# A change to a kernel

A Trainium2 kernel in Tile. Each change is traced through the code before it is run; then its result is given, and at the end why.

## The inputs

From the reference program:

~~~python
D_MODEL = 1024
BATCH = 1
SEQ = 256
DEPTH = 1
RET_HEADS = 4
RET_HEAD_DIM = D_MODEL // 2 // RET_HEADS
RET_WIDTH = RET_HEADS * RET_HEAD_DIM
RET_CHUNK = 128
DN_HEADS = 4
DN_HEAD_DIM = D_MODEL // 2 // DN_HEADS
DN_WIDTH = DN_HEADS * DN_HEAD_DIM
DN_CHUNK = 64
CONV_WIDTH = 4
ROPE_THETA = 10000.0
N_GROUPS = 4
EXPERTS_PER_GROUP = 8
N_EXPERTS = N_GROUPS * EXPERTS_PER_GROUP
TOP_K = 2
D_EXPERT = D_MODEL // 2
N_MOD = 6
NORM_EPS = 1e-6
IN_COLS = 4 * RET_WIDTH + 4 * DN_WIDTH + 2 * DN_HEADS
N_MIXERS = 4
EPS = 1e-6
POOL_WINDOWS = (2, 4, 8, 16)
POOL_GROUP = D_MODEL // len(POOL_WINDOWS)
S5_GROUP = 16
S5_GROUPS = D_MODEL // S5_GROUP
S5_STATE = 64
S5_DT_MIN = 1e-3
S5_DT_MAX = 1e-1
LRU_WIDTH = D_MODEL
LRU_BLOCKS = 4
LRU_BLOCK = LRU_WIDTH // LRU_BLOCKS
LRU_CONV = 4
LRU_C = 8.0
SB_HEADS = 16
SB_HEAD_DIM = D_MODEL // SB_HEADS
SB_Q_BLOCK = 128
FFN_HIDDEN = 2816
FFN_CONV = 3
_drawn_inputs = setup_inputs
def setup_inputs(seed=0):
    out = dict(first_inputs(seed))
    for name, value in second_inputs(seed + 1).items():
        if name != "x":
            out[name + "_2"] = value
    return out
def setup_inputs(seed=0):
    import zlib
    import numpy as np
    out = dict(_drawn_inputs(seed))
    spreads = {}
    factors = {'norm1_w': 3.449,
     'dn_norm_w': 4.595,
     'norm2_w': 3.37,
     'b_group': 23.52,
     'b_expert': 4.678,
     'final_norm_w': 102.77,
     'norm_mix_g_2': 74.585,
     'norm_ffn_g_2': 17.694,
     'pool_b_2': 123.33,
     'ffn_conv_b_2': 34.54}
    for name, (base, spread) in spreads.items():
        noise = np.random.default_rng([zlib.crc32(name.encode()), seed]).standard_normal(out[name].shape)
        drawn = base * np.exp(spread * noise) if base else spread * noise
        out[name] = __import__('jax').numpy.asarray(drawn.astype(out[name].dtype))
    for name, factor in factors.items():
        out[name] = (out[name] * factor).astype(out[name].dtype)
    return out
~~~

## The kernel

This version passes the check below. Parts that the changes do not touch are left out, as marked.

~~~python
import math
from contextlib import ExitStack
import numpy as np
import concourse.bass as bass
import concourse.tile as tile
from concourse import mybir
F32 = mybir.dt.float32
F32R = mybir.dt.float32r
I32 = mybir.dt.int32
U32 = mybir.dt.uint32
AF = mybir.ActivationFunctionType
ALU = mybir.AluOpType
# ... lines 13 to 15 left out
D = 1024
T = 256
NE = 32
SLOTS = 64
DE = 512
FH = 2816
DH = 128
EPS = 1e-6
# ... lines 24 to 30 left out
NSPLIT = 4
# ... lines 32 to 36 left out
NFS = 4
# ... lines 38 to 44 left out
ADA = {'L1': 's4 s5', 'L2': 'e4', 'L3': 's6', 'L4': 'e5', 'L5': 's7 e6', 'E': 'e7', 'F': 's10', 'G': 'e10', 'J': 's11', 'K': 'e11'}
# ... lines 46 to 49 left out
NPOOL = (0, 1)
SCRATCH = 1024
def _consts():
# ... lines 53 to 55 left out
    a["ident"] = np.eye(128, dtype=f)
    a["ones"] = np.ones((128, 128), f)
    a["ustrict"] = (j[:, None] < j[None, :]).astype(f)
    a["iota"] = np.broadcast_to(np.arange(65, dtype=f), (128, 65))
    a["eps"] = np.full((128, 1), EPS, f)
    inv = (f(10000.0) ** (-np.arange(0, DH, 2, dtype=f) / f(DH))).astype(f)
# ... lines 62 to 80 left out
    p_["dec"] = (dec * DH ** -0.5).astype(f).reshape(128, -1)
    band = np.zeros((128, 4, 3, 128))
    for g, w in enumerate(WINDOWS):
        s, t = np.arange(T)[:, None], np.arange(T)[None, :]
        b = ((s <= t) & (s > t - w)) / np.minimum(t + 1, w) - (s == t)
        band[:, g, 0] = b[:128, :128]
        band[:, g, 1] = b[:128, 128:]
        band[:, g, 2] = b[128:, 128:]
    p_["band"] = band.astype(f).reshape(128, -1)
    def pack(d):
        off, cols, n = {}, [], 0
        for k, v in d.items():
            off[k] = (n, n + v.shape[1])
            cols.append(np.ascontiguousarray(v, dtype=f))
            n += v.shape[1]
        return np.ascontiguousarray(np.concatenate(cols, 1)), off
# ... lines 97 to 103 stand in the diff
    SM_OFF[_k] = (_n, _n + _w)
    _n += _w
NSM = _n
def layout(inp):
    f = np.float32
    g = {k: np.asarray(v) for k, v in inp.items()}
    def colT(v):
        return np.ascontiguousarray(v.reshape(-1, 128).T)
    def tiles(w, n):
        k = w.shape[0] // 128
        return np.ascontiguousarray(w.reshape(k, 128, w.shape[1] // n, n).transpose(2, 1, 0, 3))
    def rep(v):
        return np.broadcast_to(np.asarray(v).reshape(1, -1), (128, v.size))
    o = {}
    o["x"] = np.ascontiguousarray(g["x"][0])
    o["pos"] = np.ascontiguousarray(g["positions"][0].reshape(2, 128).T)
    sm = {}
    sm["cT"] = colT(g["c"][0])
    sm["n1T"] = colT(g["norm1_w"][0])
    sm["n2T"] = colT(g["norm2_w"][0])
    sm["badaT"] = colT(g["b_ada"][0])
    sm["convw"] = g["conv_w"][0].T.reshape(12, 128, 4).transpose(1, 0, 2).reshape(128, 48)
    sm["alog"] = rep(np.concatenate([g["a_log"][0]] * 2))
    sm["dt"] = rep(np.concatenate([g["dt_bias"][0]] * 2))
    sm["dnw"] = rep(g["dn_norm_w"][0])
    sm["bge"] = rep(np.concatenate([g["b_group"][0], np.full(4, -NEG, f), g["b_expert"][0]]))
# ... lines 130 to 139 stand in the diff
    ab = np.zeros((D, 32), f)
    ab[:, :8] = w_in[:, 4096:]
    o["wab"] = np.ascontiguousarray(ab.reshape(8, 128, 32).transpose(1, 0, 2))
    wr = np.zeros((D, 64), f)
    wr[:, :4] = g["w_group"][0]
    wr[:, 8:40] = g["w_expert"][0]
    o["wr"] = np.ascontiguousarray(wr.reshape(8, 128, 64).transpose(1, 0, 2))
    o["w_out"] = tiles(g["w_out"][0], 512)
    o["w1"] = np.ascontiguousarray(g["w1"][0].reshape(NE, 8, 128, DE).transpose(0, 2, 1, 3))
    o["w3"] = np.ascontiguousarray(g["w3"][0].reshape(NE, 8, 128, DE).transpose(0, 2, 1, 3))
    o["w2"] = np.ascontiguousarray(g["w2"][0].reshape(NE, 4, 128, D).transpose(0, 2, 1, 3))
    o["pool_w"] = np.ascontiguousarray(g["pool_w_2"][0].reshape(4, 2, 128, 256).transpose(2, 0, 1, 3))
    fw = g["ffn_w_in_2"][0].reshape(8, 128, 2, 11, 256).transpose(3, 1, 0, 2, 4)
    o["ffn_w_in"] = np.ascontiguousarray(fw.reshape(11, 128, 8, 512))
    fo = g["ffn_w_out_2"][0].reshape(22, 128, D).transpose(1, 0, 2)
    o["ffn_w_out"] = np.ascontiguousarray(fo)
    o["ca"], o["cf"], o["cp"], o["cd"] = CA, CF, CP, CD
    return o
def build(ctx, tc, io, out, dbg=None):
    nc = tc.nc
    V, S, G, PE = nc.vector, nc.scalar, nc.gpsimd, nc.tensor
    per = ctx.enter_context(tc.tile_pool(name="per", bufs=1))
    rings = {q: ctx.enter_context(tc.tile_pool(name="ring" + q, bufs=RING_A)) for q in "ef"}
    rings["h"] = ctx.enter_context(tc.tile_pool(name="ringh", bufs=1))
    slots = []
    pp = ctx.enter_context(tc.tile_pool(name="pp", bufs=4, space=PSUM))
    ptag = ["pa"]
    def bank(tag=None):
        return pp.tile([128, 512], F32, name="ps", tag=tag or ptag[0])
    def wload(src, k, n, q=None):
        if q is None:
            q = slots.pop(0)
            slots.append(q)
# ... lines 173 to 176 left out
    def copy(dst, src):
        _alt[0] ^= 1
        if _alt[0]:
            V.tensor_copy(dst, src)
        else:
            S.activation(dst, src, AF.Copy)
    def affine(dst, src, a, b):
# ... lines 184 to 186 left out
        else:
            S.activation(dst, src, AF.Identity, scale=a, bias=b)
    def dump(name, ap):
        if dbg is not None and name in dbg:
            nc.gpsimd.dma_start(dbg[name], ap)
    sm = per.tile([128, NSM], F32, name="sm")
    nc.sync.dma_start(sm, io["small"])
    ca = per.tile([128, CA.shape[1]], F32, name="ca")
    def smv(k):
        a, b = SM_OFF[k]
        return sm[:, a:b]
    def cav(k):
        a, b = CA_OFF[k]
        return ca[:, a:b]
    ident = cav("ident")
    eps = cav("eps")
    x1 = per.tile([128, 2, D], F32, name="x1")
    g2b = per.tile([128, D], F32, name="g2b")
# ... lines 205 to 208 left out
    def rinv(dst, ss, dim):
        S.activation(dst, ss, AF.Sqrt, scale=1.0 / dim, bias=eps)
        V.reciprocal(dst, dst)
    def rsqrt(v, scale, bias):
        V.tensor_scalar(v, v, scale, bias, op0=ALU.mult, op1=ALU.add)
        G.tensor_tensor(v, v, mhalf.to_broadcast(list(v.shape)), op=ALU.pow)
    front = ExitStack()
    fl = front.enter_context(tc.tile_pool(name="frontl", bufs=1, side="right"))
# ... lines 217 to 220 left out
    def ft(shape, name, bufs=None, tag=None, dtype=F32):
        return fp.tile(shape, dtype, name=name, tag=tag or name, **({"bufs": bufs} if bufs else {}))
# ... lines 223 to 226 left out
    def t2(shape, name):
        if ptag[0] == "pa":
            return dp.tile(shape, F32, name=name, tag="t2a", bufs=N2)
        return fp.tile(shape, F32, name=name, tag="t2b", bufs=N2B)
    def split(pool, src, shape, nm, bufs, eng=None, tag=None, heng=None):
        hi = pool.tile(shape, F32R, name=nm + "h", tag=(tag or nm) + "h", bufs=bufs)
        lo = pool.tile(shape, F32R, name=nm + "l", tag=(tag or nm) + "l", bufs=bufs)
        if heng is None:
            S.activation(hi, src, AF.Copy)
        else:
            heng.tensor_copy(hi, src)
        (eng or V).tensor_tensor(lo, src, hi.bitcast(F32), op=ALU.subtract)
        return hi, lo
    def mm3(ps, ah, al, bh, bl, first, last):
        for n, (a, b) in enumerate(((ah, bh), (ah, bl), (al, bh))):
            PE.matmul(ps, lhsT=a, rhs=b, start=first and n == 0, stop=last and n == 2)
# ... lines 243 to 252 left out
    small = {"ca": (ca, io["ca"]), "pos": (pos, io["pos"]), "x": (x1, io["x"].rearrange("(t p) d -> p t d", p=128)),
             "wab": (wab, io["wab"]), "cf": (cf, io["cf"]), "wr": (wr, io["wr"]), "dec": (dect, io["cd"])}
    pairs = [(p, nm, g) for p in range(NE // 2) for nm in ("w1", "w3", "w2") for g in range(2)]
    wt = {}
    def expert_dma(key, room, pieces):
        p, nm, g = key
        k = 4 if nm == "w2" else 8
        wt[key] = room.rearrange("p a n -> p (a n)").rearrange("p (a n) -> p a n", a=k)
        for c in range(0, k, k // pieces):
            nc.sync.dma_start(wt[key][:, c:c + k // pieces], io[nm][2 * p + g][:, c:c + k // pieces])
    def loads(names):
        for i in names.split():
            if i in small:
                nc.sync.dma_start(*small[i])
            elif i[0] == "X":
                room = rings[i[1]].tile([128, 8, 512], F32, name="wt", tag="wt")
                expert_dma(pairs[len(slots)], room, 1)
                slots.append([i[1], room])
            else:
# ... lines 272 to 274 left out
                if part:
                    if n not in d:
                        d[n] = rings[i[-1]].tile([128, 8, 512], F32, name="wt", tag="wt")
                    k = slice(int(part[0]), int(part[1]))
                    nc.sync.dma_start(d[n][:, k], io[src][n][:, k])
                else:
                    d[n] = wload(io[src][n], 8, 512, i[-1])
    loads(LOADS)
    ea = ft([128, 2, 4], "ea")
    S.activation(ea, smv("alog").rearrange("p (t h) -> p t h", t=2), AF.Exp)
    silc = ft([128, 8], "silc")
    S.activation(silc, smv("cT"), AF.Silu)
    srep = fl.tile([128, 8, 32], F32, name="srep")
    G.memset(srep, 0.0)
    V.tensor_copy(srep[:, :, 0], silc)
    mhalf = ft([128, 1], "mhalf")
    G.memset(mhalf, -0.5)
    g1b = fl.tile([128, D], F32, name="g1b")
    modTf = modT.rearrange("p a b -> p (a b)")
    def ada_steps(j, rows, side):
        w = w_ada.pop(j)
        acc = fl.tile([128, 512], F32, name="acc", tag="acc", bufs=NACC)
        if rows:
            G.tensor_tensor(acc.rearrange("p (b c) -> p b c", b=4), ident[:, None, :].to_broadcast([128, 4, 128]),
                            smv("badaT")[:, 4 * j:4 * j + 4, None].to_broadcast([128, 4, 128]), op=ALU.mult)
        if j in ADA_ACT:
            for k in range(8):
                S.activation(w[:, k, :], w[:, k, :], AF.Copy, scale=silc[:, k:k + 1])
                if k % 2:
                    G.tensor_tensor(w[:, k, :], w[:, k, :], w[:, k - 1, :], op=ALU.add)
                    if k > 1:
                        G.tensor_tensor(w[:, k, :] if k < 7 or rows else acc, w[:, k, :], w[:, k - 2, :], op=ALU.add)
                    if k == 7 and rows:
                        G.tensor_tensor(acc, acc, w[:, k, :], op=ALU.add)
                yield
        elif side:
            for k in range(8):
                c = silc[:, k:k + 1]
                if k == 0 and not rows:
# ... lines 314 to 317 left out
        else:
            ps = bank("pa")
            for kk in range(2):
                for q in range(4):
                    PE.matmul(ps[32 * q:32 * q + 32, :], lhsT=srep[:, 2 * q + kk, :], rhs=w[:, 2 * q + kk, :],
# ... lines 323 to 330 left out
    def ada_sum(j, rows=False):
        for _ in ada_steps(j, rows, False):
            pass
    def ada_cols(j):
        acc = sums.pop(j)
        ps = bank("pa")
        if j in SIDE.values():
# ... lines 338 to 340 left out
            col = ps.rearrange("p (b c) -> p b c", c=64)[:, 0:4, 0]
        else:
# ... lines 343 to 345 left out
            col = ps[:, 0:4]
# ... lines 347 to 349 left out
        ps = bank("pa")
        PE.matmul(ps, lhsT=cav("ones"), rhs=acc, start=True, stop=True)
# ... lines 352 to 365 left out
        V.tensor_scalar(n, n, MAGIC, MAGIC, op0=ALU.add, op1=ALU.subtract)
# ... lines 367 to 376 left out
    sr = trig(0.0)
    cr = trig(0.25)
    S.activation(rsn[:, :, 1, :], sr, AF.Sin)
    for hf in range(2):
# ... lines 381 to 407 left out
    for i in range(2):
# ... lines 409 to 414 left out
        hi, lo = hs_[i]
        for k2 in range(2):
            ps = bank().rearrange("p (k t) -> p k t", k=2)
            for k in range(2):
                for t in range(2):
                    kk = 4 * i + 2 * k2 + k
                    PE.transpose(ps[:, k, 128 * t:128 * t + 128], xn[t][:, 128 * kk:128 * kk + 128], ident)
            for k in range(2):
                kk = 4 * i + 2 * k2 + k
# ... lines 424 to 431 left out
        for m in range(4) if KPOOL else ():
            wh, wl = split(fl, w_in[5][:, 4 * i:4 * i + 4, 128 * m:128 * m + 128], [128, 4, 128], "w", NFS,
# ... lines 434 to 436 left out
    def transposed(dst, src, a, b):
        for k2 in range(4):
# ... lines 439 to 442 left out
            for k in range(2):
                kk = 2 * k2 + k
# ... lines 445 to 459 left out
    def conv_silu(w, off, ps=None, first=()):
        first = list(first)
        if ps is None:
            ps = [bank("pb").rearrange("p (i t) -> p i t", i=2) for m in range(2)]
            for m in range(4):
                for k4 in range(2):
                    wh, wl = first.pop(0) if first else next(w)
# ... lines 467 to 476 left out
        for m in range(4):
            c = 4 * (off + m)
            for tap in range(3):
                sh = 3 - tap
# ... lines 481 to 486 left out
        ps = bank().rearrange("p (h c) -> p h c", h=4)
# ... lines 488 to 493 left out
        ps = bank()
# ... lines 495 to 509 left out
    for kk in range(2):
# ... lines 511 to 522 left out
    V.tensor_scalar(beta, beta, 1.0, None, op0=ALU.add)
# ... lines 524 to 530 left out
    V.tensor_scalar(z1, na, 2.0, None, op0=ALU.add)
    V.reciprocal(z1, z1)
    V.tensor_tensor(z1, z1, na, op=ALU.mult)
    z2 = ft([128, 2, 4], "z2")
    V.tensor_tensor(z2, z1, z1, op=ALU.mult)
# ... lines 536 to 539 left out
    V.scalar_tensor_tensor(lnu, lnu, 1.0, z1, op0=ALU.add, op1=ALU.mult)
    V.tensor_scalar(lnu, lnu, 2.0, None, op0=ALU.mult)
    V.scalar_tensor_tensor(xa, xa, 0.0, lnu, op0=ALU.max, op1=ALU.add)
# ... lines 543 to 558 left out
        ps = bank().rearrange("p (h c) -> p h c", h=4)
        PE.matmul(ps, lhsT=cav("ones"), rhs=gm, start=True, stop=True)
# ... lines 561 to 571 left out
    V.tensor_tensor(ak, ak, beta, op=ALU.mult)
# ... lines 573 to 586 left out
        ps = b4()
# ... lines 588 to 592 left out
    ps = to_nat(yk, 0)
# ... lines 594 to 606 left out
        ps = [sixteen() for t in range(2)]
# ... lines 608 to 625 left out
    ps = [bank().rearrange("p (h c) -> p h c", c=32) for t in range(2)]
# ... lines 627 to 635 left out
    ps = [bank().rearrange("p (h c) -> p h c", c=32) for t in range(2)]
# ... lines 637 to 645 left out
    ps = [bank().rearrange("p (h c) -> p h c", c=64) for t in range(2)]
# ... lines 647 to 653 left out
    ps = [bank().rearrange("p (h c) -> p h c", c=64) for t in range(2)]
# ... lines 655 to 659 left out
    ps = [bank().rearrange("p (h c) -> p h c", c=64) for t in range(2)]
# ... lines 661 to 671 left out
    G.tensor_tensor(vk, beta, rk, op=ALU.mult)
    vb = t4([128, 2, 4, DH], "vb")
    for t in range(2):
        ps = to_nat(yv, t)
        V.tensor_tensor(vb[:, t], ps, vk[:, t, :, None].to_broadcast([128, 4, DH]), op=ALU.mult)
    ada("E")
    ps = b4()
# ... lines 679 to 682 left out
    ps = b4()
# ... lines 684 to 689 left out
    ps = b4()
# ... lines 691 to 695 left out
    ps = b4()
# ... lines 697 to 709 left out
        ps = b4()
        for h in range(4):
            PE.matmul(ps[:, h, :], lhsT=ts(yq, h, t), rhs=ts(yk, h, t), start=True, stop=True)
        at = t2([128, 4, 128], "gm")
# ... lines 714 to 720 left out
    ps = b4()
    for h in range(4):
        PE.matmul(ps[:, h, :], lhsT=atT[:, 0, h, :], rhs=u0[:, h, :], start=True, stop=True)
    V.tensor_tensor(dno[:, 0], ps, rq[:, 0, :, None].to_broadcast([128, 4, DH]), op=ALU.mult)
    ps = b4()
# ... lines 726 to 728 left out
    V.tensor_tensor(oi, ps, qe[:, :, None].to_broadcast([128, 4, DH]), op=ALU.mult)
    ps = b4()
    for h in range(4):
        PE.matmul(ps[:, h, :], lhsT=atT[:, 1, h, :], rhs=v1[:, h, :], start=True, stop=True)
    V.tensor_tensor(dno[:, 1], ps, rq[:, 1, :, None].to_broadcast([128, 4, DH]), op=ALU.mult)
# ... lines 734 to 740 left out
    def nat_mm(w, xp, evac, at=None, halfway=None):
        ps = [bank("pb"), bank("pb")]
# ... lines 743 to 745 left out
        for k in range(8):
            if k == 4 and halfway:
                halfway()
            wh, wl = split(fl, w[:, k, :], [128, 512], "w", NFS, G if k in NPOOL else V)
            for t in range(2):
                if t and at == "o1" and k > 7 - NLATE:
                    late.append((k, wh, wl))
                else:
                    mm3(ps[t], xp(0, k, t), xp(1, k, t), wh, wl, k == 0, k == 7)
# ... lines 755 to 757 left out
        for t in range(2):
            for k, wh, wl in late if t else ():
                mm3(ps[t], xp(0, k, t), xp(1, k, t), wh, wl, k == 0, k == 7)
# ... lines 761 to 765 left out
    def rot_proj(j, nm):
        rT = l4([128, 4, T], nm)
        def ev(t, ps):
# ... lines 769 to 771 left out
            for a in range(2):
                V.tensor_tensor(r2[:, :, a, :], pv[:, :, 1 - a, :],
                                rsn[:, t, a, None, :].to_broadcast([128, 4, 64]), op=ALU.mult)
            V.tensor_tensor(r.rearrange("p h a c -> p h (a c)"), ps.rearrange("p (h c) -> p h c", h=4),
                            rcs[:, t].rearrange("p a c -> p (a c)")[:, None, :].to_broadcast([128, 4, 128]), op=ALU.mult)
            V.tensor_tensor(r, r, r2, op=ALU.add)
            p2 = bank("pa").rearrange("p (h c) -> p h c", h=4)
            for h in range(4):
                PE.transpose(p2[:, h, :], r[:, h].rearrange("p a c -> p (a c)"), ident)
            copy(rT[:, :, 128 * t:128 * t + 128], p2)
# ... lines 782 to 789 left out
    proj_nat(2, lambda t, ps: copy(rv[:, t].rearrange("p h c -> p (h c)"), ps))
# ... lines 791 to 793 left out
    for h in range(4):
        ps = bank("pa")
# ... lines 796 to 800 left out
    for t in range(2):
        ps = b4()
# ... lines 803 to 808 left out
        copy(reto[:, t], ps)
    dump("reto", reto)
    def headnorm(o, nm):
        sq = ft([128, 2, 4], nm)
        junk = t2([128, 512], "junk")
        for t in range(2):
            for h in range(4):
                S.activation(junk[:, 128 * h:128 * h + 128], o[:, t, h, :], AF.Square, accum_out=sq[:, t, h:h + 1])
        rsqrt(sq.rearrange("p t h -> p (t h)"), 1.0 / DH, EPS)
        return sq
    def gated(j, o, sq, w):
        def ev(t, ps):
            sg = t2([128, 4, DH], "sg")
            S.activation(sg, ps.rearrange("p (h c) -> p h c", h=4), AF.Silu)
            if w is not None:
                G.tensor_tensor(sg, sg, w[:, None, :].to_broadcast([128, 4, DH]), op=ALU.mult)
            V.tensor_tensor(o[:, t], o[:, t], sq[:, t, :, None].to_broadcast([128, 4, DH]), op=ALU.mult)
# ... lines 826 to 829 left out
    mix.append(gated(7, dno, headnorm(dno, "dsq"), smv("dnw")))
# ... lines 831 to 833 left out
    V.scalar_tensor_tensor(A2, modT[:, 4, :], 1.0, smv("n2T"), op0=ALU.add, op1=ALU.mult)
    B2 = modT[:, 3, :]
    wrB = t2([128, 8, 64], "wrB")
    G.tensor_tensor(wrB, wr, B2[:, :, None].to_broadcast([128, 8, 64]), op=ALU.mult)
    wrA = wr
    G.tensor_tensor(wrA, wr, A2[:, :, None].to_broadcast([128, 8, 64]), op=ALU.mult)
# ... lines 840 to 842 left out
    PE.matmul(psb_[:, :40], lhsT=cav("ones"), rhs=wrs[:, :40], start=True, stop=True)
    rbias = per.tile([128, 40], F32, name="rbias")
    V.tensor_tensor(rbias, psb_[:, :40], smv("bge"), op=ALU.add)
    ptag[0] = "pa"
    mh, ml = [], []
    for i in range(2):
        mh.append(fl.tile([128, 4, T], F32R, name="mh", tag="hh", bufs=2))
        ml.append(fl.tile([128, 4, T], F32R, name="ml", tag="hl", bufs=2))
        for t in range(2):
            ps = b4()
            for h in range(4):
                PE.transpose(ps[:, h, :], mix[i][:, t, 128 * h:128 * h + 128], ident)
            tc_ = slice(128 * t, 128 * t + 128)
            S.activation(mh[i][:, :, tc_], ps, AF.Copy)
            V.tensor_tensor(ml[i][:, :, tc_], ps, mh[i].bitcast(F32)[:, :, tc_], op=ALU.subtract)
# ... lines 858 to 864 left out
    for half in range(2):
        def ev(t, ps):
            tmp = fl.tile([128, 512], F32, name="xo", tag="xo", bufs=1)
            c = slice(512 * half, 512 * half + 512)
            V.tensor_tensor(tmp, ps, g1b[:, c], op=ALU.mult)
            V.tensor_tensor(x1[:, t, c], x1[:, t, c], tmp, op=ALU.add)
            S.activation(ps, x1[:, t, c], AF.Square, accum_out=ss2[:, t, half:half + 1])
            if half:
                logits(half, t)
        def logits(half, t):
            pt = b4()
            for k in range(4):
                PE.transpose(pt[:, k, :], x1[:, t, 512 * half + 128 * k:512 * half + 128 * k + 128], ident)
            xt = fl.tile([128, 4, 128], F32, name="xt", tag="acc", bufs=NACC)
            copy(xt, pt)
            if not half:
                psl.append(bank("pb"))
# ... lines 882 to 884 left out
    dump("x1", x1)
# ... lines 886 to 888 left out
    for (t, c), ps in res.items():
        PE.matmul(ps, lhsT=ident, rhs=x1[:, t, 512 * c:512 * c + 512], start=True, stop=False)
    xg = x1.rearrange("p t d -> p (t d)").rearrange("p (k s) -> p k s", k=8)
    tlws = ExitStack()
    tail_w = {}
    def load_tail():
        ringd.close()
        rings["c"] = ctx.enter_context(tc.tile_pool(name="ringc", bufs=RING_C, reuse_waits="tile"))
        slots[:] = [s for s in slots if s[0] in "efh"] + [["c", None] for i in range(RING_C)]
        tail_w["split"] = ctx.enter_context(tc.tile_pool(name="ffnw", bufs=1, reuse_waits="tile"))
        tlw = tlws.enter_context(tc.tile_pool(name="tailw", bufs=1, reuse_waits="tile"))
        def tw(shape, name):
            return tlw.tile(shape, F32, name=name)
# ... lines 902 to 916 stand in the diff
        return mp.tile(shape, dtype, name=name, tag=tag or name, **({"bufs": bufs} if bufs else {}))
    xh = mt([128, 2, D], "xh", dtype=F32R)
    xl = mt([128, 2, D], "xl", dtype=F32R)
    for t in range(2):
        V.tensor_tensor(ss2[:, t, 0:1], ss2[:, t, 0:1], ss2[:, t, 1:2], op=ALU.add)
    rinv(ss2[:, :, 0], ss2[:, :, 0], D)
    for t in range(2):
        S.activation(xh[:, t, :], x1[:, t, :], AF.Copy, scale=ss2[:, t, 0:1])
    hand = ExitStack()
    hand.enter_context(tc.manual_schedule(engines={ENG.DVE}))
    scratch, used = mt([128, 512], "router", tag="Yl"), [0]
    def sr(shape, name, dtype=F32):
        n = int(np.prod(shape[1:]))
        v = scratch[:, used[0]:used[0] + n]
        used[0] += n
        if dtype != F32:
            v = v.bitcast(dtype)
        return v.rearrange("p (a b) -> p a b", a=shape[1]) if len(shape) > 2 else v
    lg = sr([128, 2, 40], "lg")
# ... lines 936 to 938 left out
    io32 = cav("iota")[:, 0:32]
    mx = sr([128, 2, 8], "mx")
    gi = sr([128, 2, 8], "gi", dtype=U32)
    nmx = sr([128, 2], "nmx")
    pz = sr([128, 2], "pz")
    ge = sr([128, 2, 4], "ge")
# ... lines 945 to 948 left out
    for t in range(2):
        S.activation(ge[:, t, :], lg[:, t, 0:4], AF.Exp, bias=nmx[:, t:t + 1], accum_out=pz[:, t:t + 1])
    ohg = sr([128, 2, 4], "ohg")
    V.tensor_tensor(ohg, cav("iota")[:, None, 0:4].to_broadcast([128, 2, 4]), gi[:, :, 0:1].to_broadcast([128, 2, 4]),
                    op=ALU.not_equal)
    em = sr([128, 2, 32], "em")
    V.scalar_tensor_tensor(em.rearrange("p t (g e) -> p t g e", g=4), ohg[:, :, :, None].to_broadcast([128, 2, 4, 8]), -NEG,
                           lg[:, :, 8:40].rearrange("p t (g e) -> p t g e", g=4), op0=ALU.mult, op1=ALU.add)
    emx = sr([128, 2, 8], "emx")
    ei = sr([128, 2, 8], "ei", dtype=U32)
# ... lines 959 to 961 left out
    enm = sr([128, 2], "enm")
    V.tensor_scalar(enm, emx[:, :, 0], -1.0, None, op0=ALU.mult)
    ee = sr([128, 2, 8], "ee")
    ez = sr([128, 2], "ez")
    for t in range(2):
        S.activation(ee[:, t, :], emx[:, t, :], AF.Exp, bias=enm[:, t:t + 1], accum_out=ez[:, t:t + 1])
    oh = [sr([128, 2, 32], f"oh{i}") for i in range(2)]
    for i in range(2):
        V.tensor_tensor(oh[i], io32[:, None, :].to_broadcast([128, 2, 32]),
                        ei[:, :, i:i + 1].to_broadcast([128, 2, 32]), op=ALU.is_equal)
    M = sr([128, 2, 32], "M")
    V.tensor_tensor(M, oh[0], oh[1], op=ALU.add)
    psk = bank("pa")
    PE.matmul(psk[:, 0:32], lhsT=cav("ustrict"), rhs=M[:, 0, :], start=True, stop=True)
    PE.matmul(psk[:, 32:64], lhsT=cav("ustrict"), rhs=M[:, 1, :], start=True, stop=False)
    PE.matmul(psk[:, 32:64], lhsT=cav("ones"), rhs=M[:, 0, :], start=False, stop=True)
    psn = bank("pa")
    for t in range(2):
        PE.matmul(psn[:, 0:32], lhsT=cav("ones"), rhs=M[:, t, :], start=t == 0, stop=t == 1)
    V.scalar_tensor_tensor(ranks, psk[:, 0:64].rearrange("p (t e) -> p t e", t=2), 1.0, M, op0=ALU.add, op1=ALU.mult)
    def hits(q):
        OH = mt([128, 2, 4, SLOTS], "OH", dtype=F32R)
        V.tensor_tensor(OH, cav("iota")[:, None, None, 1:65].to_broadcast([128, 2, 4, SLOTS]),
                        ranks[:, :, 4 * q:4 * q + 4, None].to_broadcast([128, 2, 4, SLOTS]), op=ALU.is_equal)
        return OH
    OH = hits(0)
    big = sr([128, 1], "bigc")
    V.tensor_reduce(big, psn[:, 0:32], axis=AX.X, op=ALU.max)
    bigi = sr([128, 1], "bigi", dtype=I32)
    V.tensor_copy(bigi, big)
    for t in range(2):
        V.scalar_tensor_tensor(xl[:, t, :], x1[:, t, :], ss2[:, t, 0:1], xh.bitcast(F32)[:, t, :], op0=ALU.mult, op1=ALU.subtract)
    pg = sr([128, 2], "pg")
    V.reciprocal(pg, pz)
    V.reciprocal(ez, ez)
    pe = sr([128, 2, 2], "pe")
    V.tensor_tensor(pe, ee[:, :, 0:2], ez[:, :, None].to_broadcast([128, 2, 2]), op=ALU.mult)
    psum_ = sr([128, 2], "psum_")
    V.tensor_tensor(psum_, pe[:, :, 0], pe[:, :, 1], op=ALU.add)
    V.reciprocal(psum_, psum_)
    V.tensor_tensor(psum_, psum_, pg, op=ALU.mult)
    V.tensor_tensor(pe, pe, psum_[:, :, None].to_broadcast([128, 2, 2]), op=ALU.mult)
    for i in range(2):
        V.tensor_tensor(oh[i], oh[i], pe[:, :, i:i + 1].to_broadcast([128, 2, 32]), op=ALU.mult)
    V.tensor_tensor(gates, oh[0], oh[1], op=ALU.add)
# ... lines 1007 to 1009 left out
    def overflow():
            nmax = nc.values_load(bigi[0:1, 0:1], min_val=0, max_val=T)
            with tc.If(nmax > SLOTS):
                def h2T(k):
                    return xg[:, k, :]
                for k in range(8):
                    ps = bank()
                    for t in range(2):
                        for x in (xh, xl):
                            PE.matmul(ps[:, 128 * t:128 * t + 128], lhsT=x.bitcast(F32)[:, t, 128 * k:128 * k + 128], rhs=ident,
                                      start=x is xh, stop=x is xl)
                    affine(h2T(k), ps[:, :T], A2[:, k:k + 1], B2[:, k:k + 1])
                gov = mt([128, 2, NE], "gov")
# ... lines 1023 to 1035 stand in the diff
                        hs = mt([128, T], "hs", tag="Yh")
                        S.activation(hs, hps[0][:, :T], AF.Silu)
# ... lines 1038 to 1044 stand in the diff
                                PE.matmul(py, lhsT=hs[:, 128 * t:128 * t + 128], rhs=w2b, start=True, stop=True)
                                ty = mt([128, 512], "ty", tag="hidT")
                                V.scalar_tensor_tensor(ty, py, gcol[:, t:t + 1], g2b[:, cs], op0=ALU.mult, op1=ALU.mult)
                                PE.matmul(res[t, c], lhsT=ident, rhs=ty, start=False, stop=False)
                gather(0, OH)
    def gather(q, OH):
        for d4 in range(0, 8, 2 if q else 8):
            dn = range(d4, d4 + (2 if q else 8))
            ps = {d: bank("pa").rearrange("p (d s) -> p d s", d=2) for d in dn[::2]}
            for x in (xh, xl):
                for t, d in [(t, d) for t in range(2) for d in dn] if x is xh else [(t, d) for d in dn for t in range(2)]:
                    PE.matmul(ps[d - d % 2][:, d % 2, :], lhsT=x[:, t, 128 * d:128 * d + 128],
# ... lines 1057 to 1059 left out
    def slot_rows(p, OH):
        pt = bank("pa")
        oh = [OH.bitcast(F32)[:, t, 2 * (p % 2):2 * (p % 2) + 2].rearrange("p g s -> p (g s)") for t in range(2)]
        for t in range(2):
            PE.transpose(pt[:, 128 * t:128 * t + 128], oh[t], ident)
        for t in range(2):
            PE.matmul(pt[:, T:T + 2], lhsT=oh[t], rhs=gates[:, t, 2 * p:2 * p + 2], start=t == 0, stop=t == 1)
        oT = mt([128, T], "oT", bufs=2, dtype=F32R)
        copy(oT, pt[:, :T])
        gs = mt([128, 1], "gs", bufs=2)
# ... lines 1070 to 1074 left out
            for y in Y:
                PE.matmul(res[t, c], lhsT=oT[:, 128 * t:128 * t + 128], rhs=y, start=False, stop=False)
    slots[:] = [[q, None] for q in SLOTS_MOE] + slots
    def slot():
        s = slots.pop(0)
        slots.append(s)
        if s[1] is None:
            s[1] = rings[s[0]].tile([128, 8, 512], F32, name="wt", tag="wt")
        return s[1]
    last = NE // 2 - 1
    order = ExitStack()
    order.enter_context(tc.manual_schedule(engines={ENG.PE, ENG.SP}))
# ... lines 1087 to 1093 stand in the diff
        for nm in ("w1", "w3", "w2"):
            if p == NE // 2 - 1:
                k = 4 if nm == "w2" else 8
                for g in range(2):
                    wt[p, nm, g] = slot().rearrange("p a n -> p (a n)").rearrange("p (a n) -> p a n", a=k)
                for c in range(0, k, k // 4):
                    for g in range(2):
                        nc.sync.dma_start(wt[p, nm, g][:, c:c + k // 4], io[nm][2 * p + g][:, c:c + k // 4])
                continue
            for g in range(2):
                if (p, nm, g) not in wt:
                    expert_dma((p, nm, g), slot(), PIECES if pairs.index((p, nm, g)) in FINE else 1)
        if p == NE // 2 - 1:
            nc.sync.dma_start(tail_w["pw"], io["pool_w"])
            nc.sync.dma_start(tail_w["cp"], io["cp"])
        ph = []
        for nm in ("w1", "w3"):
            ps = bank("pa")
            for k in range(8):
                for g in range(2):
# ... lines 1114 to 1125 stand in the diff
        hidT = mt([128, 4, 128], "hidT")
        copy(hidT, ps)
        if p % 2 and p < last:
            OH = hits(p // 2 + 1)
            gather(p // 2 + 1, OH)
        if p < last:
            nxt = slot_rows(p + 1, OH)
        py = [bank("pa"), bank("pa")]
        for i in range(8):
            c, f = (i % 2, i // 2) if p == NE // 2 - 1 else (i // 4, i % 4)
            for g in range(2):
                PE.matmul(py[c][64 * g:64 * g + 64, :], lhsT=hidT[:, f, 64 * g:64 * g + 64],
                          rhs=wt[p, "w2", g][:, f, 512 * c:512 * c + 512], start=f == 0, stop=f == 3)
        Y = []
        for c in range(2):
            g2c = g2b[:, 512 * c:512 * c + 512]
            if p == last:
                Y.append(mt([128, 512], "Yf", tag="Yh" if c == 0 else "Yl"))
# ... lines 1144 to 1146 left out
            yh, yl = (mt([128, 512], "Y" + i, dtype=F32R) for i in "hl")
            S.activation(yh, py[c], AF.Copy)
            V.tensor_tensor(yl, py[c], yh.bitcast(F32), op=ALU.subtract)
# ... lines 1150 to 1154 left out
    S.activation(sqw, hid[:, 0:1], AF.Square)
    S.activation(sqw, sqw, AF.Sqrt)
    moe.close()
    slots[:] = [q for q, t in slots]
    tl = ctx.enter_context(tc.tile_pool(name="tail", bufs=1, side="right", reuse_waits="tile"))
    def tt(shape, name, bufs=None, tag=None, dtype=F32):
        return tl.tile(shape, dtype, name=name, tag=tag or name, **({"bufs": bufs} if bufs else {}))
    cp, pw, fwb, pbb = (tail_w[k] for k in ("cp", "pw", "fwb", "pbb"))
    band = cp.rearrange("p (g b c) -> p g b c", g=4, b=3)
    ffng = smv("ffngT")
    junk = tt([128, 512], "junk")
    sq = [tail_w["split"].tile([128, 512], F32R, name="sq", tag="wh", bufs=NSPLIT) for i in range(4)]
    s3 = tt([128, 2, 2], "s3")
    s4 = tt([128, 2, 2], "s4")
    s5 = tt([128, 2, 2], "s5")
# ... lines 1170 to 1177 stand in the diff
        S.activation(sq[2 * t], res[t, c], AF.Square, accum_out=s3[:, t, c:c + 1])
        V.tensor_tensor(v3[:, t, cs], res[t, c], fwb[:, cs], op=ALU.mult)
# ... lines 1180 to 1187 stand in the diff
        else:
            S.activation(sq[1], v3[:, t, cs], AF.Square, accum_out=s4[:, t, c:c + 1])
        if c:
            r3, r4 = s3[:, t, 0:1], s4[:, t, 0:1]
            V.tensor_tensor(r3, r3, s3[:, t, 1:2], op=ALU.add)
            V.scalar_tensor_tensor(r4, r3, EPS, r4, op0=ALU.mult, op1=ALU.add)
            V.tensor_scalar(r4, r4, 1.0 / D, EPS * EPS, op0=ALU.mult, op1=ALU.add)
            S.activation(s4[:, t, 1:2], s4[:, t, 1:2], AF.Sqrt, scale=1.0 / D, bias=r4)
            V.reciprocal(s4[:, t, 1:2], s4[:, t, 1:2])
            rinv(r3, r3, D)
    for t in range(2):
        for c in range(2):
            PE.matmul(res[t, c], lhsT=oT.bitcast(F32)[:, 128 * t:128 * t + 128], rhs=Y[c], start=False, stop=True)
            stats(t, c)
    ps4 = [[bank("pb") for hf in range(2)] for t in range(2)]
    zs = tt([128, 2, D], "zs")
    for t in range(2):
        tc_ = slice(128 * t, 128 * t + 128)
        for hf in range(2):
            ps = bank("pa")
            for k in range(4):
                dd = 4 * hf + k
# ... lines 1210 to 1223 stand in the diff
            for g in (2 * hf, 2 * hf + 1):
                for s_ in range(t + 1):
                    PE.matmul(ps[:, 256 * (g % 2):256 * (g % 2) + 256], lhsT=band[:, g, t + s_, :],
# ... lines 1227 to 1264 stand in the diff
    ptag[0] = "pa"
# ... lines 1266 to 1290 stand in the diff
        for f in range(n):
            fi = 4 * q + f
            hh, hl = hid_parts.pop(fi)
            wh, wl = split(tail_w["split"], w[:, f, :], [128, D], "w", NSPLIT, G)
            for t in range(2):
                tc_ = slice(128 * t, 128 * t + 128)
                for c in range(2):
                    cc = slice(512 * c, 512 * c + 512)
                    mm3(po[t][c], hh[:, tc_], hl[:, tc_], wh[:, cc], wl[:, cc], fi == 0, fi == 21)
    for j in range(11):
        up(j)
        if j >= 2 and j % 2 == 0:
            down(j // 2 - 1)
    down(5)
    for t in range(2):
        for c in range(2):
            xs = x1[:, t, 512 * c:512 * c + 512]
# ... lines 1308 to 1310 left out
def kernel(**inputs):
# ... lines 1312 to 1315 left out
    io = {k[3:]: nc.dram_tensor(k, a.shape, mybir.dt.from_np(a.dtype), kind="ExternalInput").ap() for k, a in arrays.items()}
    out = nc.dram_tensor("out_0", (T, D), F32, kind="ExternalOutput").ap()
    with tile.TileContext(nc) as tc, ExitStack() as ctx:
        build(ctx, tc, io, out)
    r = run_bass_kernel_spmd(nc, [arrays], core_ids=[0])
    return r.results[0]["out_0"].reshape(1, T, D)
~~~

## The check

Each version is built for the chip and then run in the instruction-level simulator with its race detector on. The run must end, and the outputs must be finite and agree with the reference within bounds. A version can fail by a data race, a semaphore race, a deadlock, NaN or inf, wrong values, a read of memory that it has not written, or a refusal by the build. The simulator fills memory that was never written with NaN and refuses most reads of bytes that still belong to an earlier tile. Tile gives a tile its slot at its first write; tiles of one tag take their slots in the order in which the code first writes them, while other ready work may be reordered; a deadlock over slots is found when the kernel is built. The race detector takes semaphore waits and drains, with what follows from them, as order. Queue order serves between TensorE's matmuls and transposes, except in the row-tile case below; on another engine it does not order a compute instruction's write after an earlier compute instruction's read, whatever the distance. It also counts as data races, when nothing orders them, two engines on one PSUM bank and 32-partition quadrant, reads included; two matmuls from different row tiles of one tiling mode into one bank and quadrant; and two Pool instructions in which different Q7 cores both read or both write the same 16 partitions, the cores being counted from each operand's start partition. A wait on an engine's compute instruction covers its earlier compute instructions. Most reads of SBUF or PSUM bytes last written under another tensor's name are refused, padding included.

## Change 1, to the kernel above

~~~diff
--- before.py
+++ after.py
@@ -97,7 +97,7 @@
     return pack(a), pack(f_), p_["band"], p_["dec"]
 (CA, CA_OFF), (CF, CF_OFF), CP, CD = _consts()
 SMALL = [("cT", 8), ("n1T", 8), ("n2T", 8), ("badaT", 48), ("convw", 48), ("alog", 8), ("dt", 8), ("dnw", 128),
-         ("bge", 40), ("fnT", 8), ("mixgT", 8), ("ffngT", 8), ("fconvw", 132), ("fconvb", 44)]
+         ("bge", 40), ("fnT", 8), ("mixgT", 8), ("ffngT", 8), ("pbT", 8), ("psT", 8), ("fconvw", 132), ("fconvb", 44)]
 SM_OFF = {}
 _n = 0
 for _k, _w in SMALL:
@@ -130,10 +130,11 @@
     sm["fnT"] = colT(g["final_norm_w"])
     sm["mixgT"] = colT(g["norm_mix_g_2"][0])
     sm["ffngT"] = colT(g["norm_ffn_g_2"][0])
+    sm["pbT"] = colT(g["pool_b_2"][0])
+    sm["psT"] = colT(g["pool_scale_2"][0])
     sm["fconvw"] = g["ffn_conv_w_2"][0].T.reshape(44, 128, 3).transpose(1, 0, 2).reshape(128, 132)
     sm["fconvb"] = colT(g["ffn_conv_b_2"][0])
     o["small"] = np.ascontiguousarray(np.concatenate([sm[k] for k, _ in SMALL], 1).astype(f, copy=False))
-    o["rows"] = np.ascontiguousarray(np.stack([g["final_norm_w"], g["pool_b_2"][0], g["pool_scale_2"][0]]).reshape(1, -1))
     o["w_ada"] = tiles(g["w_ada"][0], 512)
     w_in = g["w_in"][0]
     o["w_in"] = tiles(np.ascontiguousarray(w_in[:, :4096]), 512)
@@ -902,15 +903,19 @@
         cp = tw([128, CP.shape[1]], "cp")
         pw = tw([128, 4, 2, 256], "pw")
         rows = tw([128, 3, D], "rows")
-        rf = rows.rearrange("p i d -> p (i d)")
-        nc.sync.dma_start(rf[0:1, :], io["rows"])
-        V.tensor_tensor(rows[0:1, 1, :], rows[0:1, 1, :], rows[0:1, 2, :], op=ALU.mult)
-        for i in range(6):
-            ps = bank("pa")
-            PE.matmul(ps, lhsT=cav("ones")[0:1, :], rhs=rf[0:1, 512 * i:512 * i + 512], start=True, stop=True)
-            copy(rf[:, 512 * i:512 * i + 512], ps)
         fwb, psb = rows[:, 0, :], rows[:, 2, :]
-        tail_w.update(cp=cp, pw=pw, fwb=fwb, pbb=rows[:, 1, :], psb=psb)
+        tail_w.update(cp=cp, pw=pw, rows=rows, fwb=fwb, pbb=rows[:, 1, :], psb=psb, pool=tlw)
+    def tail_rows():
+        bp = tail_w["pool"].tile([128, 8], F32, name="bp", tag="bp")
+        V.tensor_tensor(bp, smv("pbT"), smv("psT"), op=ALU.mult)
+        for i, col in enumerate((smv("fnT"), bp, smv("psT"))):
+            for hf in range(2):
+                dg = tail_w["pool"].tile([128, 4, 128], F32, name="dg", tag="dg", bufs=2)
+                G.tensor_tensor(dg, ident[:, None, :].to_broadcast([128, 4, 128]),
+                                col[:, 4 * hf:4 * hf + 4, None].to_broadcast([128, 4, 128]), op=ALU.mult)
+                ps = bank("pa")
+                PE.matmul(ps, lhsT=cav("ones"), rhs=dg.rearrange("p b c -> p (b c)"), start=True, stop=True)
+                copy(tail_w["rows"][:, i, 512 * hf:512 * hf + 512], ps)
     moe = ExitStack()
     mp = moe.enter_context(tc.tile_pool(name="moe", bufs=1, side="right", reuse_waits="tile"))
     def mt(shape, name, bufs=None, tag=None, dtype=F32):
@@ -1023,13 +1028,13 @@
                 V.tensor_scalar(gov, ranks, float(SLOTS), None, op0=ALU.is_gt)
                 V.tensor_tensor(gov, gov, gates, op=ALU.mult)
                 with tc.For_i(0, NE, 1) as e:
-                    gcol = sr([128, 2], "gcol")
+                    gcol = mt([128, 2], "gcol")
                     V.tensor_copy(gcol, gov[:, :, bass.ds(e, 1)].rearrange("p t o -> p (t o)"))
                     for f in range(4):
                         hps = [bank(), bank()]
                         for i, nm in enumerate(("w1", "w3")):
                             for k4 in range(0, 8, 4):
-                                wb = mt([128, 4, 128], "wb", tag="hid")
+                                wb = mt([128, 4, 128], "wb", tag="Yl")
                                 nc.sync.dma_start(wb, io[nm][bass.ds(e, 1), :, k4:k4 + 4, 128 * f:128 * f + 128].rearrange("o p k n -> (o p) k n"))
                                 for k in range(k4, k4 + 4):
                                     PE.matmul(hps[i][:, :T], lhsT=wb[:, k - k4, :], rhs=h2T(k), start=k == 0, stop=k == 7)
@@ -1038,7 +1043,7 @@
                         V.tensor_tensor(hs, hs, hps[1][:, :T], op=ALU.mult)
                         for c in range(2):
                             cs = slice(512 * c, 512 * c + 512)
-                            w2b = mt([128, 512], "wb", tag="hid")
+                            w2b = mt([128, 512], "wb", tag="Yl")
                             nc.sync.dma_start(w2b, io["w2"][bass.ds(e, 1), :, f, cs].rearrange("o p n -> (o p) n"))
                             for t in range(2):
                                 py = bank()
@@ -1087,7 +1092,6 @@
     for key in pairs[8:11]:
         expert_dma(key, slot(), 1)
     gather(0, OH)
-    overflow()
     for p in range(NE // 2):
         if p == 12:
             load_tail()
@@ -1114,12 +1118,17 @@
                     PE.matmul(ps[64 * g:64 * g + 64, :], lhsT=xg[:, k, 128 * (p % 2) + 64 * g:128 * (p % 2) + 64 * g + 64], rhs=wt[p, nm, g][:, k, :],
                               start=k == 0, stop=k == 7)
             ph.append(ps)
+            if nm == "w1":
+                hid = mt([128, DE], "hid")
+                S.activation(hid, ps, AF.Silu)
+                if not p:
+                    overflow()
         oT, gs = slot_rows(0, OH) if not p else nxt
-        hid = mt([128, DE], "hid")
-        S.activation(hid, ph[0], AF.Silu)
         V.scalar_tensor_tensor(hid, ph[1], gs, hid, op0=ALU.mult, op1=ALU.mult)
         if p:
             scatter(*prev, 1)
+        if p == 13:
+            tail_rows()
         ps = b4()
         for f in range(4):
             PE.transpose(ps[:, f, :], hid[:, 128 * f:128 * f + 128], ident)
@@ -1170,8 +1179,6 @@
     v3 = tt([128, 2, D], "v3")
     xT = tt([128, 8, T], "dT")
     mf, psb = smv("mixgT"), tail_w["psb"]
-    for g in range(4):
-        G.tensor_tensor(pw[:, g], pw[:, g], psb[:, None, 256 * g:256 * g + 256].to_broadcast([128, 2, 256]), op=ALU.mult)
     def stats(t, c):
         cs = slice(512 * c, 512 * c + 512)
         tc_ = slice(128 * t, 128 * t + 128)
@@ -1180,8 +1187,12 @@
         ps = bank("pa").rearrange("p (h c) -> p h c", h=4)
         for d in range(4):
             PE.transpose(ps[:, d, :], v3[:, t, 512 * c + 128 * d:512 * c + 128 * d + 128], ident)
-        V.tensor_tensor(xT[:, 4 * c:4 * c + 4, tc_], ps, mf[:, 4 * c:4 * c + 4, None].to_broadcast([128, 4, 128]),
-                        op=ALU.mult)
+        if t:
+            for d in range(4):
+                S.activation(xT[:, 4 * c + d, tc_], ps[:, d, :], AF.Copy, scale=mf[:, 4 * c + d:4 * c + d + 1])
+        else:
+            V.tensor_tensor(xT[:, 4 * c:4 * c + 4, tc_], ps, mf[:, 4 * c:4 * c + 4, None].to_broadcast([128, 4, 128]),
+                            op=ALU.mult)
         if c and t:
             V.scalar_tensor_tensor(sq[3], v3[:, t, cs], 1.0, v3[:, t, cs], op0=ALU.mult, op1=ALU.mult,
                                    accum_out=s4[:, t, c:c + 1])
@@ -1210,14 +1221,15 @@
                 PE.matmul(ps[:, 256 * (k // 2):256 * (k // 2) + 256], lhsT=xT[:, dd, tc_], rhs=pw[:, dd // 2, dd % 2, :],
                           start=k % 2 == 0, stop=k % 2 == 1)
             cs = slice(512 * hf, 512 * hf + 512)
-            if hf:
-                V.tensor_scalar(zs[:, t, cs], ps, s4[:, t, 1:2], None, op0=ALU.mult)
-            else:
-                S.activation(zs[:, t, cs], ps, AF.Copy, scale=s4[:, t, 1:2])
+            V.scalar_tensor_tensor(zs[:, t, cs], ps, s4[:, t, 1:2], psb[:, cs], op0=ALU.mult, op1=ALU.mult)
     for t in range(2):
         V.scalar_tensor_tensor(x1[:, t, :], v3[:, t, :], s3[:, t, 0:1], pbb, op0=ALU.mult, op1=ALU.add)
     pre = []
     w0 = wload(io["ffn_w_in"][0], 8, 512)
+    def pre_split(i, vg):
+        c = 256 * vg + 128 * i
+        pre.append(split(tail_w["split"], w0[:, :, c:c + 128], [128, 8, 128], "w", NSPLIT))
+    pre_split(0, 0)
     for t in range(2):
         for hf in range(2):
             ps = ps4[t][hf]
@@ -1227,38 +1239,43 @@
                               rhs=zs[:, s_, 256 * g:256 * g + 256], start=s_ == 0, stop=s_ == t)
             cs = slice(512 * hf, 512 * hf + 512)
             V.tensor_tensor(x1[:, t, cs], x1[:, t, cs], ps, op=ALU.add)
-            S.activation(junk, x1[:, t, cs], AF.Square, accum_out=s5[:, t, hf:hf + 1])
-        r5 = s5[:, t, 1:2]
-        V.tensor_scalar(s5[:, t, 0:1], s5[:, t, 0:1], 1.0 / D, EPS, op0=ALU.mult, op1=ALU.add)
-        S.activation(r5, r5, AF.Sqrt, scale=1.0 / D, bias=s5[:, t, 0:1])
-        V.reciprocal(r5, r5)
-        for hf in range(2):
-            cs = slice(512 * hf, 512 * hf + 512)
-            V.tensor_scalar(v3[:, t, cs], x1[:, t, cs], r5, None, op0=ALU.mult)
     dump("x4", x1)
-    for i in range(2):
-        for vg in range(2):
-            c = 256 * vg + 128 * i
-            pre.append(split(tail_w["split"], w0[:, :, c:c + 128], [128, 8, 128], "w", NSPLIT))
-    gh, gl = [], []
     tlws.close()
     ffp = ExitStack()
     ff = ffp.enter_context(tc.tile_pool(name="ffn", bufs=1, side="right", reuse_waits="tile"))
-    for k2 in range(4):
-        ps = bank("pa").rearrange("p (k t) -> p k t", k=2)
+    def rows_T(x, hi, lo):
+        for k2 in range(4):
+            ps = bank("pa").rearrange("p (k t) -> p k t", k=2)
+            for t in range(2):
+                for k in range(2):
+                    PE.transpose(ps[:, k, 128 * t:128 * t + 128], x[:, t, 128 * (2 * k2 + k):128 * (2 * k2 + k) + 128], ident)
+            for k in range(2):
+                kk = 2 * k2 + k
+                S.activation(hi[:, kk, :], ps[:, k, :], AF.Copy, scale=ffng[:, kk:kk + 1])
+            for k in range(2):
+                kk = 2 * k2 + k
+                V.scalar_tensor_tensor(lo[:, kk, :], ps[:, k, :], ffng[:, kk:kk + 1], hi.bitcast(F32)[:, kk, :],
+                                       op0=ALU.mult, op1=ALU.subtract)
+    gh, gl = (ff.tile([128, 8, T], F32R, name="g" + c, tag="g" + c) for c in "hl")
+    gh0, gl0 = tt([128, 8, T], "gh0", tag="dT", dtype=F32R), tt([128, 8, T], "gl0", tag="zs", dtype=F32R)
+    rows_T(x1, gh0, gl0)
+    for i, vg in ((0, 1), (1, 0), (1, 1)):
+        pre_split(i, vg)
+    r5 = ff.tile([128, T], F32, name="r5", tag="r5")
+    def norm_row():
+        psr = bank("pa")
         for t in range(2):
-            for k in range(2):
-                PE.transpose(ps[:, k, 128 * t:128 * t + 128], v3[:, t, 128 * (2 * k2 + k):128 * (2 * k2 + k) + 128], ident)
-        h = ff.tile([128, 2, T], F32R, name="gh", tag="gh", bufs=4)
-        l = ff.tile([128, 2, T], F32R, name="gl", tag="gl", bufs=4)
-        for k in range(2):
-            g = ffng[:, 2 * k2 + k:2 * k2 + k + 1]
-            S.activation(h[:, k, :], ps[:, k, :], AF.Copy, scale=g)
-        for k in range(2):
-            g = ffng[:, 2 * k2 + k:2 * k2 + k + 1]
-            V.scalar_tensor_tensor(l[:, k, :], ps[:, k, :], g, h.bitcast(F32)[:, k, :], op0=ALU.mult, op1=ALU.subtract)
-            gh.append(h[:, k, :])
-            gl.append(l[:, k, :])
+            for hf in range(2):
+                S.activation(junk, x1[:, t, 512 * hf:512 * hf + 512], AF.Square, accum_out=s5[:, t, hf:hf + 1])
+            r = s5[:, t, 1:2]
+            V.tensor_scalar(s5[:, t, 0:1], s5[:, t, 0:1], 1.0 / D, EPS, op0=ALU.mult, op1=ALU.add)
+            S.activation(r, r, AF.Sqrt, scale=1.0 / D, bias=s5[:, t, 0:1])
+            V.reciprocal(r, r)
+            dg = ff.tile([128, 128], F32, name="dg", tag="dg", bufs=2)
+            V.tensor_scalar(dg, ident, r, None, op0=ALU.mult)
+            PE.matmul(psr[:, 128 * t:128 * t + 128], lhsT=cav("ones"), rhs=dg, start=True, stop=True)
+            V.tensor_scalar(v3[:, t], x1[:, t], r, None, op0=ALU.mult)
+        S.activation(r5, psr[:, :T], AF.Copy)
     cw, cb = smv("fconvw"), smv("fconvb")
     ptag[0] = "pb"
     po = [[bank() for c in range(2)] for t in range(2)]
@@ -1266,25 +1283,38 @@
     hid_parts = {}
     def up(j):
         w = wload(io["ffn_w_in"][j], 8, 512) if j else None
-        for i in range(2):
-            ys = []
-            for vg in range(2):
-                m = 22 * vg + 2 * j + i
-                c = 256 * vg + 128 * i
-                wh, wl = split(tail_w["split"], w[:, :, c:c + 128], [128, 8, 128], "w", NSPLIT) if j else pre.pop(0)
-                ps = bank()
-                for k in range(8):
-                    mm3(ps[:, :T], wh[:, k, :], wl[:, k, :], gh[k], gl[k], k == 0, k == 7)
-                y = ff.tile([128, T], F32, name="yf", tag="yf", bufs=4)
-                S.activation(y, ps[:, :T], AF.Identity, scale=cw[:, 3 * m + 2:3 * m + 3], bias=cb[:, m:m + 1])
-                for tap in range(2):
-                    sh = 2 - tap
-                    V.scalar_tensor_tensor(y[:, sh:], ps[:, :T - sh], cw[:, 3 * m + tap:3 * m + tap + 1], y[:, sh:],
-                                           op0=ALU.mult, op1=ALU.add)
-                ys.append(y)
-            S.activation(ys[1], ys[1], AF.Silu)
-            G.tensor_tensor(ys[0], ys[0], ys[1], op=ALU.mult)
-            hid_parts[2 * j + i] = split(ff, ys[0], [128, T], "hf", 8)
+        def product(i, vg):
+            c = 256 * vg + 128 * i
+            wh, wl = split(tail_w["split"], w[:, :, c:c + 128], [128, 8, 128], "w", NSPLIT) if j else pre.pop(0)
+            ps = bank()
+            for k in range(8):
+                h, l = (gh, gl) if j else (gh0, gl0)
+                mm3(ps[:, :T], wh[:, k, :], wl[:, k, :], h[:, k, :], l[:, k, :], k == 0, k == 7)
+            return ps
+        tiles = [(i, vg) for i in range(2) for vg in range(2)]
+        ahead = [product(*m) for m in tiles[:0 if j else 2]]
+        if not j:
+            norm_row()
+        ys = []
+        for i, vg in tiles:
+            m = 22 * vg + 2 * j + i
+            ps = ahead.pop(0) if ahead else product(i, vg)
+            if not j:
+                V.tensor_tensor(ps[:, :T], ps[:, :T], r5, op=ALU.mult)
+            y = ff.tile([128, T], F32, name="yf", tag="yf", bufs=4)
+            S.activation(y, ps[:, :T], AF.Identity, scale=cw[:, 3 * m + 2:3 * m + 3], bias=cb[:, m:m + 1])
+            for tap in range(2):
+                sh = 2 - tap
+                V.scalar_tensor_tensor(y[:, sh:], ps[:, :T - sh], cw[:, 3 * m + tap:3 * m + tap + 1], y[:, sh:],
+                                       op0=ALU.mult, op1=ALU.add)
+            ys.append(y)
+            if j + vg == 0 and i:
+                rows_T(v3, gh, gl)
+            if vg:
+                S.activation(ys[1], ys[1], AF.Silu)
+                G.tensor_tensor(ys[0], ys[0], ys[1], op=ALU.mult)
+                hid_parts[2 * j + i] = split(ff, ys[0], [128, T], "hf", 8)
+                ys = []
     def down(q):
         n = min(4, 22 - 4 * q)
         w = wload(io["ffn_w_out"][:, 4 * q:4 * q + n, :], n, D)
~~~

### Trace

1. Hunks in order.
   - `SMALL` gains `pbT` and `psT` (16 columns of `sm`), `layout` fills them, and `o["rows"]` goes.
   - `load_tail` loses the row DMA, six K=1 matmuls and copies. `tail_rows` is new: `bp`, two `dg` buffers in the `tailw` pool, six `pa` banks, writing `rows`.
   - `overflow`: `gcol` moves from `sr` to `mt`; `wb` and `w2b` move from tag `hid` to `Yl`.
   - `overflow()` moves from before the loop to p=0 after the w1 product. `hid` and its Silu move up with it.
   - `tail_rows()` is called at p=13.
   - The `pw *= psb` multiplies go. `stats` uses ScalarE for t=1. `zs` is now ps·`s4[:, t, 1:2]`·psb.
   - The s5/v3 block leaves the band loop; `pre_split(0, 0)` moves early; `rows_T`, `gh0`/`gl0` (tags `dT`, `zs`), `r5` and `norm_row` are new.
   - `up` is reordered, with a special case for j=0.

2. Are the new small columns written and aligned? `SM_OFF` walks `SMALL`, and `o["small"]` concatenates in that same order. `colT` of 1024 values gives [128, 8], matching width 8. `sm` is loaded by one DMA, so both columns are written. `io["rows"]` had one printed reader, and that line is deleted.

3. Does `tail_rows` rebuild the right rows? `dg[p,b,c] = ident[p,c]*col[p,4*hf+b]`. Under an all-ones stationary, output column 128b+c is col[c,4hf+b] = v[128(4hf+b)+c], that is feature 512hf+128b+c. It goes to `rows[:, i, 512*hf:...]` on all partitions. i=0 is `fnT` (`fwb`), i=1 is `bp` = pool_b·pool_scale (`pbb`), i=2 is `psT` (`psb`). The old code formed the same three. GpSimd touches only SBUF here (`ident`, `sm`, `bp`, `dg`), so the Trainium skill's PSUM page, by which GpSimd cannot reach PSUM, is respected; every operand starts at partition 0, so cores stay on their own partitions.

4. Can the six banks at p=13 block? `pp` has 4 buffers per tag. Before them in `pa` come ph[0] and ph[1], read by the Silu and by `V.scalar_tensor_tensor(hid, ph[1], gs, hid, ...)`, both traced earlier. Each of the six is one matmul then one `copy`, so the fifth waits only for the first copy. `dg` with 2 buffers is released by its matmul: third trip waits on the first matmul. PE program order follows the same sequence, so no cycle forms. `load_tail` ran at p=12, so `tail_w["pool"]` exists; the pool is not closed until `tlws.close()`. `fwb` is first read in `stats`, after p=15.

5. Space in `tailw`: cp 6 KiB, pw 8 KiB, rows 12 KiB, now plus 4 KiB and 32 bytes. The ring sizes lie in left-out lines, so the total cannot be formed. No verdict rests on it.

6. `overflow` inside p=0: which tags are live? `hid` has just been written by Silu and is read after the block, so `wb` in tag `hid` (one buffer) would have stuck; it is now in `Yl`. Does `Yl` hold anything? Yes, `scratch`, the router tile. Is it accessed inside or after the If? `gcol` was the inside access and is now `mt`. `gov`, `hs`, `ty` are `mt` tiles. `ranks` and `gates` are read at every later p, while `yl` takes tag `Yl` at p=0 in the passing code, so they cannot lie in `scratch`. The last printed scratch read is `nc.values_load(bigi[0:1, 0:1], ...)`, before the If. So `scratch` can be released before `wb` is first written. `Yl` is 2048 bytes, and `wb` [128,4,128] and `w2b` [128,512] are 2048 bytes each.

7. Does the overflow block spoil `xg`? The w1 matmuls of p=0 have read `xg`; `affine(h2T(k), ...)` overwrites it, a tracked write after read; `gather(0, OH)` at the end rebuilds it before w3 reads it. `hid` already holds silu of the right product. Banks: ph[0] is released after Silu; hps take two and py one, and gather takes four once those are free. `OH` remains live past the block: `slot_rows(0, OH)` and, at the end of p=0, `slot_rows(p + 1, OH)` still read it. Weights for p=0: 8 earlier pairs plus `pairs[8:11]` make 11, and p=0 needs the first 6, so SP has no new DMA before the block.

8. Early `hid` for later p, say p=7: the Silu writes the single `hid` buffer after p=6's transposes, which precede p=7's w1 on PE. At p=15 `sqw` reads `hid[:, 0:1]`, the last tile, before `moe.close()`. No cycle.

9. Does the pool scaling stay equal? Old: pw column n of group g times psb[256g+n], then times `s4[:, t, 1:2]`. New: `V.scalar_tensor_tensor(zs[:, t, cs], ps, s4[:, t, 1:2], psb[:, cs], ...)`. In bank half hf, column 256(k//2)+n is feature 512hf+256(k//2)+n, matching cs. One PSUM input, one SBUF input, SBUF pointer: legal. The t=1 ScalarE copies scale by `mf[:, 4c+d]`, the same column as the broadcast, and one engine reads that bank.

10. `gh0` and `gl0` slots: `dT` was xT, last read by the pool matmuls; `zs` was last read by the band matmuls. x1 needs those matmuls' results before `rows_T(x1, ...)` transposes it. All four tiles are 8192 bytes. No reader of xT or zs follows.

11. Split slots: `sq` takes four `wh` buffers, released by stats; the four `pre` splits take four `wh`/`wl`. Order appended is (0,0),(0,1),(1,0),(1,1), and `pre.pop(0)` consumes in `tiles` order. up(1) needs a buffer that product(0,0) frees.

12. up(0) by hand. products (0,0),(0,1) take two banks; `norm_row` takes a third. The two psr matmuls use columns 0–127 and 128–255, each start and stop: the second clears bits of the bank, not data, as the PSUM page has it, and nothing accumulates further. psr column c holds r[c], copied to `r5` on all partitions. Then `V.tensor_tensor(ps[:, :T], ps[:, :T], r5, ...)`: fp32, one PSUM input, same address in and out. Product columns are tokens, so scaling by r per column equals normalising first; both conv taps and the bias come after. Tile (1,0): its product is the fourth bank, then `rows_T(v3, gh, gl)` uses four more, each freed by its S and V reads. The y readers of earlier banks are all traced before, so no wait points forward.

13. Is `v3` normalised before that? `V.tensor_scalar(v3[:, t], x1[:, t], r, ...)` in `norm_row` covers both t. up(1) uses gh, gl, fully written for kk 0..7. `junk`, `s5` accumulators are written before being read; s5 arithmetic is the old one. `r5` now names the tile, and `r` the slice. `ys` resets after each vg=1, and `hid_parts` keys 0..21 all appear.

14. tailw readers after `tlws.close()`: cp, pw, rows and bp all end in the band loop or earlier. `ff` adds r5 1 KiB and dg 1 KiB; the right-side total cannot be formed from the printed lines.

15. Weighing: no fault was met. The riskiest access is `wb` taking `Yl` from the router tile inside the If; it is closed by `gcol = mt([128, 2], "gcol")` together with `values_load` standing before the If. What remains is unseen space and left-out lines. The forecast is that the version passes.

Verdict before the run: it passes the check (chance of passing: 82 in 100).

### Result

The version passed the check.

## Why change 1 passed

A near version deadlocked:

~~~text
DeadlockException: Deadlock detected!
Tile wb_2533 (needed by I-2534, InstDMACopy from kernel.py::1038) is waiting for a slot of tag 'Yl' of pool 'moe' (bufs=1); all of that tag's slots are held by router_2334.
If the tiles on a line above must be live at the same time, raise bufs= for their tag or give some of them another tag.
  line 1348, in kernel: with tile.TileContext(nc) as tc, ExitStack() as ctx:
~~~

From that version to this one:

~~~diff
--- before.py
+++ after.py
@@ -1029,5 +1029,5 @@
                 V.tensor_tensor(gov, gov, gates, op=ALU.mult)
                 with tc.For_i(0, NE, 1) as e:
-                    gcol = sr([128, 2], "gcol")
+                    gcol = mt([128, 2], "gcol")
                     V.tensor_copy(gcol, gov[:, :, bass.ds(e, 1)].rearrange("p t o -> p (t o)"))
                     for f in range(4):
~~~

The weakest place is the router scratch, one buffer of tag `Yl`: `scratch, used = mt([128, 512], "router", tag="Yl"), [0]`. The change moves `overflow()` to just after `S.activation(hid, ps, AF.Silu)` at p=0. There `hid` is still to be read by the later `V.scalar_tensor_tensor(hid, ph[1], gs, hid, ...)`, so `wb` and `w2b` leave tag `hid` for `Yl`. They can get that slot only if nothing still needs the scratch once `wb` is first written.

`gcol = mt([128, 2], "gcol")` secures this. `gcol` is written before the `wb` DMA and read after it, in `V.scalar_tensor_tensor(ty, py, gcol[:, t:t + 1], ...)`. With `sr` it is a view of `scratch`, so the router tile must outlive the `wb` that waits for its slot. The near version differs only in that line, and its message says so: `wb_2533` waits for tag `'Yl'` with bufs=1, held by `router_2334`. With `gcol` in a tile of its own, the last printed scratch read is `nc.values_load(bigi[0:1, 0:1], ...)`, ahead of the If.

In the version before the change the same `sr` line was harmless, because `wb` then used tag `hid`. The rule, that a tag's single slot must be released before its next tile is written, comes from the message.

On a chip. No chip run of this version is shown, and a pass in the simulator leaves that open.

The trace in hindsight. Step 6 decided it: it asked who still uses the `Yl` slot and closed that with `gcol` in `mt` and `values_load` before the If; the first of these is the difference the near run isolates.

One detail of step 6 is too wide: in the printed code `ranks` is read after p=0 only by `hits` at odd p below the last, and `gates` by `slot_rows` up to p=14, not both at every later p. Its conclusion stands, since both are still read after `yl` takes `Yl` at p=0. The figures recount: 4 KiB plus 32 bytes added in `tailw`, 8192 bytes for the `dT` and `zs` tiles, 11 weight pairs with 6 needed at p=0, keys 0 to 21.

Steps 5 and 14 left space open because of left-out lines; the pass settles it. Step 6 placed `ranks` and `gates` outside the scratch by inference, their allocation being left out; the built program agrees.

To carry over. When a temporary is moved to another single-buffer tag, list every view carved from the tile that holds that slot and check that none is read or written after the new tile's first write, nor anywhere inside the If or loop that holds that write, including small views made inside a loop.
